# A change to a kernel

A Trainium2 kernel in raw Bass. Each change is traced through the code before it is run; then its result is given, and at the end why.

## The inputs

From the reference program:

~~~python
D_MODEL = 1024
BATCH = 1
SEQ = 512
DEPTH = 1
SSD_HEADDIM = 64
SSD_HEADS = 24
SSD_INNER = SSD_HEADS * SSD_HEADDIM
SSD_GROUPS = 4
SSD_STATE = 128
SSD_CONV = 5
SSD_CHUNK = 128
SSD_BC = 2 * SSD_GROUPS * SSD_STATE
XBC_DIM = SSD_INNER + SSD_BC
S5_GROUP = 16
S5_WIDTH = 768
S5_GROUPS = S5_WIDTH // S5_GROUP
S5_STATE = 64
N_BRANCHES = 2
IN_COLS = SSD_INNER + XBC_DIM + 2 * SSD_HEADS + S5_WIDTH + N_BRANCHES * D_MODEL
SPLITS = (SSD_INNER, SSD_INNER + XBC_DIM, SSD_INNER + XBC_DIM + 2 * SSD_HEADS,
          SSD_INNER + XBC_DIM + 2 * SSD_HEADS + S5_WIDTH)
N_EXPERTS = 16
EXPERT_FF = 2816
CAPACITY_FACTOR = 2
DEEPNORM_ALPHA = (2.0 * DEPTH) ** 0.25
DEEPNORM_BETA = (8.0 * DEPTH) ** -0.25
LN_EPS = 1e-5
RMS_EPS = 1e-5
F32 = jnp.float32
kernel_name = "hybrid_ssd_s5_ec_moe_deepnorm"
~~~

The reference program's inputs, by name, type and shape:

~~~text
x: float32 [1, 512, 1024]
w_in: float32 [1, 1024, 6960]
conv_w: float32 [1, 5, 2560]
conv_b: float32 [1, 2560]
ssd_a_log_f: float32 [1, 24]
ssd_a_log_b: float32 [1, 24]
ssd_dt_bias_f: float32 [1, 24]
ssd_dt_bias_b: float32 [1, 24]
ssd_d: float32 [1, 24]
ssd_norm_g: float32 [1, 1536]
w_out_ssd: float32 [1, 1536, 1024]
s5_a_re_f: float32 [1, 48, 64]
s5_a_im_f: float32 [1, 48, 64]
s5_log_step_f: float32 [1, 48]
s5_a_re_b: float32 [1, 48, 64]
s5_a_im_b: float32 [1, 48, 64]
s5_log_step_b: float32 [1, 48]
s5_b_re: float32 [1, 48, 64, 16]
s5_b_im: float32 [1, 48, 64, 16]
s5_c_re: float32 [1, 48, 16, 64]
s5_c_im: float32 [1, 48, 16, 64]
s5_d: float32 [1, 768]
w_glu_a: float32 [1, 768, 1024]
w_glu_b: float32 [1, 768, 1024]
w_o: float32 [1, 1024, 1024]
ln1_g: float32 [1, 1024]
ln1_b: float32 [1, 1024]
w_router: float32 [1, 1024, 16]
w_e1: float32 [1, 16, 1024, 2816]
w_e3: float32 [1, 16, 1024, 2816]
w_e2: float32 [1, 16, 2816, 1024]
ln2_g: float32 [1, 1024]
ln2_b: float32 [1, 1024]
~~~

## The kernel

This version passes the check below. Parts that the changes do not touch are left out, as marked.

~~~python
from contextlib import ExitStack
import numpy as np
import concourse.bass as bass
from concourse import mybir
F32 = mybir.dt.float32
ALU = mybir.AluOpType
ACT = mybir.ActivationFunctionType
AX = mybir.AxisListType
P = 128
D_MODEL, SEQ = 1024, 512
KT = D_MODEL // P
TT = SEQ // P
HEADS, HEADDIM, GROUPS = 24, 64, 4
HG = HEADS // GROUPS
GI = HG * HEADDIM
INNER = HEADS * HEADDIM
XBC = INNER + 2 * GROUPS * P
CONV = 5
S5_W, S5_K, S5_P = 768, 16, 64
S5_G = S5_W // S5_K
GP = S5_G // 2
# ... lines 22 to 49 left out
class Space:
    def __init__(self, arena, at, end):
        self.arena, self.at, self.end = arena, at, end
    def take(self, *shape, parts=P):
        n = int(np.prod(shape))
        v = self.arena[0:parts, self.at:self.at + n]
        self.at += n
        assert self.at <= self.end, (self.at, self.end)
        if len(shape) > 1:
            names = "abcdef"[:len(shape)]
            v = v.rearrange(f"p ({' '.join(names)}) -> p {' '.join(names)}", **dict(zip(names, shape)))
        return v
# ... lines 62 to 106 left out
def encoder(nc, A, out):
# ... lines 108 to 113 left out
    FIRST_Z = FIRST_XBC + XBC // 512
# ... lines 115 to 119 left out
    FIRST_MIX = FIRST_Z + GROUPS
    NW = 2
# ... lines 122 to 128 left out
    with ExitStack() as ctx:
        WORDS = 57040
        arena = ctx.enter_context(nc.sbuf_tensor("arena", [P, WORDS], F32))
        ps = ctx.enter_context(nc.psum_tensor("ps", [P, 8, 512], F32))
        def sem(name):
            return ctx.enter_context(nc.semaphore(name))
# ... lines 135 to 148 left out
        wring = Space(arena, W0, WORDS).take(NW, KT, 512)
# ... lines 150 to 152 left out
        top = W0 - router_words - S5_W // P * SEQ - INNER // P * SEQ
        H = Space(arena, top, W0)
        yT = H.take(INNER // P, SEQ)
        s5_end = H.at
        ysT = H.take(S5_W // P, SEQ)
        w_r, logit_rows = H.take(2, KT, EXPERTS), H.take(2, EXPERTS)
        uT = ysT
        S = Space(arena, R.at, s5_end)
# ... lines 161 to 172 left out
        small = S.take(31, 2, GP)
# ... lines 174 to 195 left out
        S = Space(arena, R.at, top)
# ... lines 197 to 210 left out
        S = Space(arena, S.at, top)
        dmat, emat, gmat = S.take(2, HG, P), S.take(HG, P), S.take(2, HG, P)
        S = Space(arena, S2.at - 4 * SEQ, top)
        diff_f, diff_b = S.take(HG, P), S.take(HG, P)
        bc_prod = S.take(SEQ)
        cum_rows = S.take(2, 2, HG, P)
        state_bank = (2, 3)
        S = Space(arena, late_at, top)
        small_at = S.at
        mix = S.take(TT, D_MODEL)
        mixT = S.take(2, KT, P)
        mix_end = S.at
        aside_at = S.at
        x_res = S.take(TT, D_MODEL)
        lnrow = S.take(2, D_MODEL)
        h = S.take(TT, D_MODEL)
        stats, mv = S.take(2, 6), S.take(TT, 4)
        hT = S.take(KT, P)
        ring_at = S.at
# ... lines 230 to 236 stand in the diff
        acc = x_res
        ASIDE = 7
        unit_place, unit_behind = ring_places(unit_size, ring_at, WORDS, {ASIDE: aside_at})
        S = Space(arena, small_at, mix_end)
        slot_no = S.take(CAP)
        aff, slotv = S.take(TT, EXPERTS), S.take(TT, EXPERTS)
        S3 = Space(arena, S.at, small_at + D_MODEL)
# ... lines 244 to 249 left out
        over = Space(arena, S3.at, mix_end).take(TT, 2, EXPERTS)
        hid = S.take(FF)
        sel, selg = S.take(TT, 2, CAP), S.take(TT, 2, CAP)
        selgT = S.take(TT, P)
# ... lines 254 to 263 stand in the diff
        var_ready std_ready h_ready xres_loaded ln_loaded hT_ps hT_copied wr_loaded logit_ps max_ready
        rexp_done aff_ready affT_ps late_consts threshold_ready threshold_ps over_ready slot_ps wr_scaled rows_ps
        sel_ready xin_ps xin_copied
# ... lines 267 to 270 left out
        slice_loaded = [sem(f"slice_loaded_{i}") for i in range(NW)]
# ... lines 272 to 276 left out
        for i, (which, p, j) in enumerate(GROUPS_E):
# ... lines 278 to 283 left out
            elif which == 2 and j == BLOCKS - 1:
# ... lines 285 to 292 left out
        def _(sp):
            for c in range(TT):
                sp.dma_start(x_nat[:, c], A["x"][0][P * c:P * c + P]).then_inc(x_loaded[c], 16)
            def released(i):
                if i < FIRST_GATE:
                    return (s.u_ps, U_SLICES[i + 1]) if i < 3 else (s.dt_ps, 1)
                if i < FIRST_XBC:
                    return s.gate_ps, TT * (i - FIRST_GATE + 1)
                if i < FIRST_Z:
# ... lines 302 to 311 stand in the diff
                    if i >= NW:
                        sp.wait_ge(*released(i - NW))
                    src = w_rows[name].rearrange("(k p) n -> p k n", p=P)[:, k0:k0 + nk, c0:c0 + w]
                    sp.dma_start(wring[:, i % NW, 0:nk, 0:w], src).then_inc(slice_loaded[i % NW], 16)
            def toeplitz_blocks(q):
                sp.wait_ge(s.toep_built, q + 1)
                sp.dma_start(toep_dram.rearrange("(g j) w -> j g w", j=2 * S5_K)[:, QB * q:QB * q + QB, :],
                             toep.rearrange("p g i k -> p g (i k)")).then_inc(s.toep_stored, 16)
                sp.wait_ge(s.toep_stored, 16 * (q + 1))
                for b in range(2):
                    for t in range(T):
# ... lines 323 to 325 left out
                        sp.dma_start(M[r0:r0 + S5_K, QB * q:QB * q + QB, b * T * S5_K:(b + 1) * T * S5_K], src).then_inc(s.toep_loaded, 16)
            def y_to_dram(q):
                sp.wait_ge(s.y5_copied, q + 1)
                for b in range(2):
                    for t in range(T):
                        r0 = b * T * S5_K + t * S5_K
                        dst = y_dram.rearrange("(g b k) t c -> b t k g c", b=2, k=S5_K)[b, t, :, QB * q:QB * q + QB, :]
                        sp.dma_start(dst, y5[r0:r0 + S5_K].rearrange("p (g c) -> p g c", g=QB)).then_inc(s.y5_stored, 16)
            slices(0, FIRST_GATE + 1)
            sp.dma_start(w_r[:, 0], A["w_router"][0].rearrange("(k p) e -> p k e", p=P)).then_inc(s.wr_loaded, 16)
            sp.wait_ge(s.u_stored, 16 * (S5_W // P))
            for b in range(2):
                for t in range(T):
                    r0 = b * T * S5_K + t * S5_K
                    sp.dma_start(U[r0:r0 + S5_K], u_dram.rearrange("(g b j) s c -> b s j g c", b=2, j=S5_K)[b, t]).then_inc(s.u_loaded, 16)
            slices(FIRST_GATE + 1, FIRST_GATE + 2)
            sp.wait_ge(s.m_cleared, 1)
# ... lines 343 to 352 left out
            sp.wait_ge(s.y5_stored, 16 * 2 * T * NQ)
            sp.wait_ge(s.g_stored, 16 * GATES)
            sp.wait_ge(s.cum_stored, 16)
            for i in range(GROUPS * TT):
                g, c = divmod(i, TT)
                if i >= 2:
                    sp.wait_ge(s.diff_ready, i - 1)
                rows = cum_dram[:, HEADS * c + HG * g:HEADS * c + HG * g + HG, :].rearrange("d h q -> d (h q)")
                sp.dma_start(cum_rows[:, i % 2].rearrange("p d h q -> p d (h q)"), rows.partition_broadcast(P)).then_inc(cum_loaded[i % 2], 16)
# ... lines 362 to 365 left out
            sp.wait_ge(s.gate_ready, (GROUPS - 1) * TT)
            sp.dma_start(ty5, y_dram.rearrange("(n p) t c -> p n (t c)", p=P)).then_inc(s.yT5_loaded, 16)
            slices(FIRST_MIX + 1, FIRST_MIX + 2)
            sp.wait_ge(s.yt_copied, 3 * GROUPS * TT)
            sp.wait_ge(s.g_stored, 16 * GATES)
            for half in range(2):
                for j in range(2):
                    sp.dma_start(sg[:, half, j], g_dram[2 * half + j]).then_inc(s.sg_loaded, 16)
# ... lines 374 to 379 stand in the diff
            sp.wait_ge(s.mix_ready, 2 * TT)
            for u, n_ in enumerate(unit_size):
                which, p, j = GROUPS_E[u // 2]
                rows = (256 * j, 2) if which < 2 else (BANKS[j][0], BANKS[j][1] // P)
                if u == ASIDE:
                    sp.wait_ge(s.h_ready, TT)
                elif unit_place[u] + n_ > W0 - router_words and unit_behind[u] is None:
                    sp.wait_ge(s.wo_ps, 2 * TT)
                    sp.wait_ge(s.max_ready, TT)
                freed = [v for v in (unit_behind[u], u - LANDINGS) if v is not None and v >= 0]
                if freed:
                    sp.wait_ge(*unit_released[max(freed)])
                if u < 2 * BY_ROWS:
                    for e in range(2):
                        src = w_e[which][2 * p + e][rows[0]:rows[0] + P * rows[1]].rearrange("(p k) d -> k p d", k=rows[1])[u % 2]
                        at = unit_place[u] + FF * e
                        sp.dma_start(arena[:, at:at + FF], src).then_inc(unit_loaded[u % LANDINGS], 16)
                else:
                    src = w_e[which][2 * p + u % 2][rows[0]:rows[0] + P * rows[1]].rearrange("(p k) d -> p (k d)", k=rows[1])
                    sp.dma_start(arena[:, unit_place[u]:unit_place[u] + n_], src).then_inc(unit_loaded[u % LANDINGS], 16)
            for c in range(TT):
                sp.wait_ge(*((s.ln2_ready, c + 1) if c < TT - 1 else (s.ln2_last, 1)))
                sp.dma_start(out[0][P * c:P * c + P], acc[:, c, :]).then_inc(s.out_stored, 16)
            sp.wait_ge(s.out_stored, 16 * TT)
        def state_maps(eng, n, tmp, q):
            if q >= 1:
                eng.wait_ge(s.in_ready, q)
            gs = slice(QB * q, QB * q + QB)
            tmp = [x.rearrange("p (g i k) -> p g i k", g=QB, k=S5_K) for x in tmp]
            for d in range(2):
# ... lines 410 to 420 left out
                else:
                    ins.then_inc(s.w_ready, 1)
                    eng.wait_ge(s.w_ready, q + 1)
                    n.wait()
        @block.gpsimd
        def _(pool):
# ... lines 427 to 529 left out
            pool.wait_ge(s.yT5_loaded, 16)
            for k in range(S5_W // P):
                pool.tensor_copy(ysT[:, k, :].rearrange("p (c s) -> p c s", s=T),
                                 ty5[:, k, :].rearrange("p (s c) -> p c s", s=T)).then_inc(s.ysT_ready, 1)
# ... lines 534 to 540 left out
            for c in range(TT - 1):
                pool.wait_ge(s.ln2_scaled, c + 1)
                pool.tensor_tensor(acc[:, c, :], acc[:, c, :], lnrow[:, 1, :], ALU.add).then_inc(s.ln2_ready, 1)
        @block.scalar
        def _(act):
            n = Steps(act, s.act_step)
            def f(out, in_, func, **kw):
                return act.activation(out, in_, func, **kw)
# ... lines 549 to 564 left out
            for d, side in enumerate("fb"):
                c = slice(d * HEADS, (d + 1) * HEADS)
                act.dma_start(dt_bias[:, c], A["ssd_dt_bias_" + side][0].partition_broadcast(P)).then_inc(s.broadcasts_loaded, 16)
                act.dma_start(a_neg[:, c], A["ssd_a_log_" + side][0].partition_broadcast(P)).then_inc(s.broadcasts_loaded, 16)
            act.dma_start(d_row, A["ssd_d"][0].partition_broadcast(P)).then_inc(s.broadcasts_loaded, 16)
            for r, name in enumerate(("s5_b_re", "s5_b_im")):
# ... lines 571 to 581 stand in the diff
                  ACT.Copy).then_inc(s.u_copied, 1)
                act.wait_ge(s.u_copied, c + 1)
                act.dma_start(u_dram[P * c:P * (c + 1)], uT[:, c, :].rearrange("p (s c) -> p s c", s=T)).then_inc(s.u_stored, 16)
                if c == 3:
                    act.wait_ge(s.rot_angle, 1)
                    f(rot_flat[1], ang, ACT.Sin)
                    f(ang_half, ang, ACT.Sin, scale=0.5).then_inc(s.rot_sin, 1)
            act.wait_ge(s.dt_abs, 1)
            f(w_end[:, :, :], w_end[:, :, :], ACT.Exp, scale=-1.0).then_inc(s.dt_exp, 1)
            act.wait_ge(s.dt_exp, 1)
            f(w_end[:, :, :], w_end[:, :, :], ACT.Ln, bias=ones[:, 0:1]).then_inc(s.dt_ln, 1)
            act.wait_ge(s.broadcasts_loaded, 80)
            f(a_neg, a_neg, ACT.Exp).then_inc(s.dt_ln, 1)
            def input_blocks(q):
                act.wait_ge(s.w_ready, q + 1)
# ... lines 597 to 605 left out
                r.then_inc(s.in_ready, 1)
            def output_blocks(q):
                act.wait_ge(s.v_ready, q + 1)
                if q >= 2:
                    act.wait_ge(s.y5_ps, q - 1)
# ... lines 611 to 615 left out
                r.then_inc(s.bd_ready, 1)
            def gate(t, bank):
                act.wait_ge(s.gate_ps, t + 1)
                if t >= 1:
                    act.wait_ge(s.g_stored, 16 * t)
                f(gstage, ps[:, bank, :], ACT.Sigmoid).then_inc(s.gate_copied, 1)
                act.wait_ge(s.gate_copied, t + 1)
                act.dma_start(g_dram[t // TT, :, t % TT, :], gstage).then_inc(s.g_stored, 16)
            def first_channels(t, bank):
                act.wait_ge(s.gate_ps, t + 1)
                f(xraw0[:, t - GATES, 2:2 + SEQ], ps[:, bank, :], ACT.Copy).then_inc(s.gate_copied, 1)
# ... lines 627 to 638 left out
            H = HEADS
# ... lines 640 to 711 left out
            def z_gate(g, c):
                act.wait_ge(s.z_ps, g * TT + c + 1)
                if g >= 2 and c == 0:
                    act.wait_ge(s.gate_ready, (g - 1) * TT)
                f(zg[g % 2][:, c, :], ps[:, int(g * TT + c == 1), 0:GI], ACT.Silu).then_inc(s.z_silu, 1)
# ... lines 717 to 719 left out
            def dt_matrix(i):
                g, c = divmod(i, TT)
                if i >= 2:
                    act.wait_ge(s.g_ready, i - 1)
# ... lines 724 to 727 left out
            def root(i):
                act.wait_ge(s.gate_ready, i + 1)
                n.link(f(ty[:, 1], ty[:, 3], ACT.Square, accum_out=rms[:, i % 2, 0:1]))
                f(rms[:, i % 2, 1:2], rms[:, i % 2, 0:1], ACT.Sqrt, scale=1.0 / GI, bias=eps_col).then_inc(s.rms_sqrt, 1)
            def y_copied(i):
                g, c = divmod(i, TT)
                act.wait_ge(s.yt_ps, i + 1)
                for j in range(3):
                    f(yT[:, 3 * g + j, P * c:P * c + P], ps[:, 1, P * j:P * (j + 1)], ACT.Copy,
                      scale=norm_g[:, 3 * g + j:3 * g + j + 1]).then_inc(s.yt_copied, 1)
# ... lines 738 to 746 left out
            for i in range(GROUPS * TT):
                g, c = divmod(i, TT)
                if i + 2 < GROUPS * TT:
                    decays(i + 2)
                if i + 3 < GROUPS * TT:
                    dt_matrix(i + 3)
                if i >= 1:
                    y_copied(i - 1)
                root(i)
# ... lines 756 to 769 stand in the diff
                    if c >= 2:
                        act.wait_ge(s.wo_ps, 2 * (c - 1))
                    f(mixT[:, c % 2, 4 * j:4 * j + 4, :].rearrange("p a b -> p (a b)"), ps[:, 2 * j, :], ACT.Copy).then_inc(s.mixT_copied, 1)
# ... lines 773 to 775 left out
            def x_transposed(c):
                for j in range(2):
# ... lines 778 to 780 left out
                    f(hT[:, 4 * j:4 * j + 4, :].rearrange("p a b -> p (a b)"), ps[:, x_bank(c, j), :], ACT.Copy).then_inc(s.hT_copied, 1)
            def exponents(c):
                act.wait_ge(s.max_ready, c + 1)
                f(ex_t[:, c, :], logit[:, c, :], ACT.Exp, scale=-1.0, bias=sm[:, 0, c:c + 1], accum_out=sm[:, 1, c:c + 1]).then_inc(s.rexp_done, 1)
# ... lines 785 to 795 left out
            def token_columns(p):
                for j in range(2):
                    act.wait_ge(s.xin_ps, 2 * p + j + 2)
                    f(xin[:, 4 * j:4 * j + 4, :].rearrange("p a b -> p (a b)"), ps[:, j, :], ACT.Copy).then_inc(s.xin_copied, 1)
            def first_token_columns():
                for i, (bank, k0, k1) in enumerate(((6, 0, 2), (7, 2, 4), (6, 4, KT))):
                    act.wait_ge(s.xin_ps, i + 1)
                    f(xin[:, k0:k1, :].rearrange("p a b -> p (a b)"), ps[:, bank, 0:P * (k1 - k0)], ACT.Copy).then_inc(s.xin_copied, 1)
# ... lines 804 to 807 left out
            def hidden_columns(p, banks):
                for i in banks:
                    c0, w = BANKS[i]
                    act.wait_ge(s.hidT_ps, 6 * p + i + 1)
                    f(hid[:, c0:c0 + w], ps[:, i, 0:w], ACT.Copy).then_inc(s.hidT_copied, 1)
            def expert_rows(p):
                for j in range(2 if p + 1 < PAIRS else 1):
# ... lines 815 to 817 left out
                    f(ye[:, 512 * j:512 * j + 512], ps[:, 6 + j, :], ACT.Copy).then_inc(s.ye_copied, 1)
            first_token_columns()
            for p in range(PAIRS):
                gated(p)
                hidden_columns(p, range(6))
                if p == 0:
                    act.wait_ge(s.up_ps, 12)
                    for i, name in enumerate(("ln2_g", "ln2_b")):
                        act.dma_start(lnrow[:, i, :], A[name][0].partition_broadcast(P)).then_inc(s.ln_loaded, 16)
                act.wait_ge(s.selT_ps, p + 1)
                f(selgT.rearrange("p a b -> p (a b)"), ps[:, 2, :], ACT.Copy).then_inc(s.selT_copied, 1)
# ... lines 829 to 831 left out
            for c in range(TT):
                act.wait_ge(s.ln2_var, c + 1)
                f(mv[:, c, 2:3], mv[:, c, 1:2], ACT.Sqrt, bias=eps_col).then_inc(s.ln2_std, 1)
                if c < TT - 1:
                    act.wait_ge(s.ln2_rows, 2 * c + 2)
                    act.wait_ge(s.ln2_scale, c + 1)
                    f(acc[:, c, :], acc[:, c, :], ACT.Copy, scale=mv[:, c, 3:4]).then_inc(s.ln2_scaled, 1)
        @block.tensor
        def _(pe):
            def mm(out, lhsT, rhs, a, z):
                return pe.matmul(out, lhsT, rhs, start=a, stop=z)
            used = [0]
            def slice_wait():
                i = used[0]
# ... lines 846 to 856 stand in the diff
                pe.wait_ge(x_loaded[c], 16)
                if i >= 2:
                    pe.wait_ge(s.xT_copied, i - 1)
# ... lines 860 to 862 left out
            def parameters_transposed():
                pe.wait_ge(s.params_loaded, 16 * PARAMS)
                pe.wait_ge(s.ls_filled, 1)
# ... lines 866 to 874 left out
            for i in range(S5_W // P):
                if i in U_SLICES:
                    w, i0 = slice_wait(), i
# ... lines 878 to 884 left out
            w = slice_wait()
# ... lines 886 to 888 left out
            r.then_inc(s.dt_ps, 1)
            gate_w = [None]
            def gate(t, bank):
                if t % TT == 0:
                    gate_w[0] = slice_wait()
# ... lines 894 to 896 left out
                r.then_inc(s.gate_ps, 1)
            def first_channels(t, bank):
                if t == GATES:
                    gate_w[0] = slice_wait()
# ... lines 901 to 912 left out
            H = HEADS
# ... lines 914 to 1005 left out
            def z_tile(g, c, w):
                t = g * TT + c
                if t >= 2:
                    pe.wait_ge(s.z_silu, t)
# ... lines 1010 to 1012 left out
            def added_states(g, j):
                for d, c in ((0, j), (1, TT - 1 - j)):
# ... lines 1015 to 1018 left out
                    mm(ps[:, state_bank[d], 0:GI], bn[:, c, P * g:P * g + P], xw[:, d, :], True, True).then_inc(s.st_ps, 1)
            def scores(i):
                g, c = divmod(i, TT)
                if i >= 1:
                    pe.wait_ge(s.g_ready, i)
# ... lines 1024 to 1028 left out
                mm(ps[:, 4, 0:P], bT[:, g, q], cT[:, g, q], True, True).then_inc(s.cb_ps, 1)
            def y_products(i):
                g, c = divmod(i, TT)
                q = slice(P * c, P * c + P)
                pe.wait_ge(s.carried, 6 * (g + 1))
                if i >= 1:
                    pe.wait_ge(s.gate_ready, i)
                if c >= 1:
                    mm(ps[:, 6, 0:GI], cT[:, g, q], st[:, g % 2, 0, c - 1, :], True, True)
                if c < TT - 1:
                    mm(ps[:, 7, 0:GI], cT[:, g, q], st[:, g % 2, 1, c, :], True, True)
                pe.wait_ge(s.g_ready, i + 1)
                for j in range(HG):
                    h0 = GI * g + HEADDIM * j
                    r = mm(ps[:, 5, HEADDIM * j:HEADDIM * j + HEADDIM], gmat[:, i % 2, j, :], xs[:, c, h0:h0 + HEADDIM], True, True)
                r.then_inc(s.yd_ps, 1)
            def y_transposed(i):
                pe.wait_ge(s.yn_ready, i + 1)
                if i >= 1:
                    pe.wait_ge(s.yt_copied, 3 * i)
# ... lines 1049 to 1065 stand in the diff
            pe.wait_ge(s.silu_done, 17)
            pe.wait_ge(s.nat_copied, 16)
            scores(0)
            pe.wait_ge(s.silu_done, 20)
# ... lines 1070 to 1073 left out
            pe.wait_ge(s.z_silu, 2)
            scores(1)
            for i in range(GROUPS * TT):
                g, c = divmod(i, TT)
                y_products(i)
                if i + 2 < GROUPS * TT:
                    scores(i + 2)
                if g + 1 < GROUPS and c < TT - 1:
                    added_states(g + 1, c)
                if i >= 1:
                    y_transposed(i - 1)
                if i + Z_AHEAD < GROUPS * TT:
                    if (i + Z_AHEAD) % TT == 0:
                        w = slice_wait()
                    z_tile(*divmod(i + Z_AHEAD, TT), w)
                else:
# ... lines 1090 to 1115 stand in the diff
                    for k in range(4):
                        kk = 4 * j + k
                        r = pe.transpose(ps[:, 2 * j, P * k:P * k + P], mix[:, c, P * kk:P * kk + P], ident)
                    r.then_inc(s.mixT_ps, 1)
            def out_product(c, between, late):
                pe.wait_ge(s.mixT_copied, 2 * (c + 1))
                if c == 1:
                    pe.wait_ge(s.mix_read, 4 * TT)
                if c >= 2:
                    pe.wait_ge(s.wo_read, 2 * (c - 1))
                for j in range(2):
                    if c == 0:
                        w_o.append(slice_wait())
                    for k in range(KT):
                        r = mm(ps[:, o_bank[c % 2][j], :], mixT[:, c % 2, k, :], w_o[j][:, k, :], k == 0, k == KT - 1)
# ... lines 1131 to 1135 left out
            def x_transposed(c, j):
# ... lines 1137 to 1141 left out
                for k in range(4):
                    kk = 4 * j + k
# ... lines 1144 to 1303 left out
        def _(dve):
            n = Steps(dve, s.dve_step)
            tt, ts, stt = dve.tensor_tensor, dve.tensor_scalar, dve.scalar_tensor_tensor
            def reduce_phase(out, x, k, tmp, ready=None):
                n.link(ts(k, x, 1.0 / TWO_PI, ROUND, ALU.mult, ALU.add))
                n.link(ts(k, k, -ROUND, None, ALU.add))
                n.link(stt(tmp, k, -PI_1, x, ALU.mult, ALU.add))
                n.link(stt(out, k, -PI_2, tmp, ALU.mult, ALU.add))
                n.link(stt(tmp, k, -PI_3, out, ALU.mult, ALU.add))
                r = ts(out, tmp, PI_LIM, -PI_LIM, ALU.min, ALU.max)
                if ready is None:
                    n.link(r)
                else:
                    r.then_inc(ready, 1)
                    dve.wait_ge(ready, 1)
# ... lines 1319 to 1325 left out
            def maps(q):
                gs = slice(QB * q, QB * q + QB)
                if q >= 1:
                    dve.wait_ge(s.v_ready, q)
                if q >= 2:
                    dve.wait_ge(s.toep_ps, q - 1)
                    dve.wait_ge(s.bd_ready, q - 1)
                tv = [x.rearrange("p g c -> p (g c)")[:, 0:QB * 80].rearrange("p (g i k) -> p g i k", g=QB, k=S5_K) for x in (zr, zi, t1, t2)]
                for d in range(2):
# ... lines 1335 to 1346 left out
                    else:
                        ins.then_inc(s.v_ready, 1)
                        n.wait()
                        dve.wait_ge(s.v_ready, q + 1)
# ... lines 1351 to 1358 left out
            r.then_inc(s.ls_filled, 1)
# ... lines 1360 to 1367 left out
            n.done(tt(eye2, ident[0:32, 0:16], ident[0:32, 16:32], ALU.add))
            dve.tensor_copy(par.rearrange("p a b c -> p (a b c)"), ps[:, 4, 0:6 * GP]).then_inc(s.par_ready, 1)
            dve.wait_ge(s.par_ready, 1)
            n.wait()
            n.done(tt(d_diag, first(eye2, GP), last(d_col, S5_K), ALU.mult))
# ... lines 1373 to 1387 stand in the diff
            n.done(tt(v(17), v(16), v(14), ALU.subtract))
            n.done(tt(v(18), v(13), v(5), ALU.mult))
            n.done(tt(v(19), v(13), v(15), ALU.mult))
            tt(v(20), a_re, a_re, ALU.mult)
            n.link(tt(v(21), a_im, a_im, ALU.mult))
            n.link(tt(v(22), v(20), v(21), ALU.add))
# ... lines 1394 to 1396 left out
            cmul(v(25), v(26), v(17), v(18), a_re, v(24), [small[:, 27 + i] for i in range(4)])
# ... lines 1398 to 1401 left out
            tb = [vc.rearrange("p a b c d e -> p (a b c d e)")[:, GP * S5_K * i:GP * S5_K * (i + 1)].rearrange("p (g k) -> p g k", g=GP)
# ... lines 1403 to 1500 left out
            half = CONV // 2
# ... lines 1502 to 1542 left out
            def mixing_matrix(i):
# ... lines 1544 to 1555 left out
                tt(o, o, dmat[:, i % 2], ALU.mult).then_inc(s.g_ready, 1)
# ... lines 1557 to 1571 left out
            for i in range(GROUPS * TT):
# ... lines 1573 to 1588 left out
                for y in terms:
                    n.link(tt(y0, y0, y, ALU.add))
                y = ps[:, 5, 0:GI]
                n.link(tt(y, y, y0, ALU.add))
                dve.wait_ge(s.z_silu, g * TT + c + 1)
                tt(ty[:, 3], y, zg[g % 2][:, c], ALU.mult).then_inc(s.gate_ready, 1)
                if i + 2 < GROUPS * TT:
                    mixing_matrix(i + 2)
                if i + 3 < GROUPS * TT:
                    decay_exponents(i + 3)
# ... lines 1599 to 1623 stand in the diff
                n.wait()
                dve.bn_aggr(mv[:, c, 0:2], stats).then_inc(ready, 1)
            def centred(x, out, c):
                n.link(stt(out, x, mv[:, c, 0:1], lnrow[:, 0, :], ALU.subtract, ALU.mult))
            def normed(out, c):
                return stt(out, out, mv[:, c, 3:4], lnrow[:, 1, :], ALU.mult, ALU.add)
            def residual(c, j):
                dve.wait_ge(s.wo_ps, 2 * c + j + 1)
                stt(x_res[:, c, 512 * j:512 * j + 512], x_res[:, c, 512 * j:512 * j + 512], ALPHA,
                    ps[:, o_bank[c % 2][j], :], ALU.mult, ALU.add).then_inc(s.wo_read, 1)
            def logits(c):
                lg = logit[:, c, :]
                dve.wait_ge(s.logit_ps, c + 1)
                n.link(stt(lg, logit_rows[:, 0, :], mv[:, c, 0:1], ps[:, 5, EXPERTS * c:EXPERTS * c + EXPERTS], ALU.mult, ALU.subtract))
                n.link(stt(lg, lg, mv[:, c, 3:4], logit_rows[:, 1, :], ALU.mult, ALU.subtract))
# ... lines 1639 to 1753 left out
~~~

## The check

Each version is built for the chip and then run in the instruction-level simulator with its race detector on. The run must end, and the outputs must be finite and agree with the reference within bounds. A version can fail by a data race, a semaphore race, a deadlock, NaN or inf, wrong values, a read of memory that it has not written, or a refusal by the build. The simulator fills memory that was never written with NaN and refuses most reads of bytes that still belong to an earlier tile.

## Change 1, to the kernel above

~~~diff
--- before.py
+++ after.py
@@ -230,7 +230,37 @@
         sg = S.take(2, 2, TT, 512)
         sg_u = S.take(TT, 512)
         tmix = S.take(512)
-        m_bank = ((2, 3, 0, 4), (1, 5, 6, 7))
+        m_bank = (2, 3, 0, 4)
+        product_banks = (1, 5, 6, 7, 2, 3, 0, 4)
+        HALF, GK, OK = SEQ // 2, 3, 6
+        S = Space(arena, ring_at + 11640, top)
+        lhs_glu = S.take(4, GK, HALF)
+        rhs_glu = S.take(4, GK, HALF)
+        rhs_out = [S.take(OK, HALF) for _ in range(2)]
+        flat_rest = lambda x, rest: x.rearrange(rest)[:, OK * HALF:OK * HALF + 2 * HALF].rearrange("p (t w) -> p t w", t=2)
+        with_sixth = S.take(2, HALF)
+        with_fifth, one = flat_rest(mixT, "p a k t -> p (a k t)"), flat_rest(lnrow, "p a d -> p (a d)")
+        rhs_out += [mixT.rearrange("p a k t -> p (a k t)")[:, 0:OK * HALF].rearrange("p (k t) -> p k t", k=OK),
+                    lnrow.rearrange("p a d -> p (a d)")[:, 0:OK * HALF].rearrange("p (k t) -> p k t", k=OK)]
+        S = Space(arena, ring_at - TT * D_MODEL - 2 * 6 - TT * 4 - KT * P, ring_at)
+        lhs_out = [S.take(OK, HALF) for _ in range(2)] + [yT[:, 0:OK, HALF:SEQ], S.take(OK, HALF)]
+        terms_at = lambda m, k: 2 * k if m == 1 else 8 + 4 * (m - 1) + k
+        mix_at = lambda m, n: n if m == 0 else TT + 7 * (m - 1) + n
+        sums_at = lambda m, n: 7 * (m - 1) + n
+        mix_slice = lambda m: FIRST_MIX + m + (m > 2)
+        def factors(m):
+            y, nk, w = (yT, OK, [wring[:, (mix_slice(m) + j) % NW, 0:OK] for j in range(2)]) if m % 3 == 2 else (
+                ysT, GK, [wring[:, mix_slice(m) % NW, GK * j:GK * j + GK] for j in range(2)])
+            a = [[y[:, nk * k:nk * k + nk, HALF * r:HALF * r + HALF] for k in range(2)] for r in range(2)]
+            b = [[w[k][:, :, HALF * q:HALF * q + HALF] for q in range(2)] for k in range(2)]
+            return a, b
+        P1, P5, P6, P7, P2, P3, P4 = range(7)
+        def product(m, x):
+            return ps[:, product_banks[(7 * (m - 1) + x) % 8], :].rearrange("p (t w) -> p t w", t=2)
+        def quarter(buf, r, q):
+            return buf[:, 2 * r:2 * r + 2, HALF * q:HALF * q + HALF]
+        quarters = ((1, 1), (0, 0), (0, 1), (1, 0))
+        quarter_product = (P7, P2, P3, P4)
         def x_bank(c, j):
             return 0 if c == TT - 1 and j else 1
         o_bank = ((3, 4), (6, 7))
@@ -254,10 +284,10 @@
         xin = S.take(KT, P)
         ye = hT.rearrange("p a b -> p (a b)")
         names = """b_loaded params_loaded broadcasts_loaded consts_ready xT_ps xT_copied vec_ps u_ps u_copied u_stored u_loaded
-        dt_ps dt_abs dt_exp dt_ln da_ready seg_ps seg_exp ls_filled step_exp lr_ready tanh_done theta_ready
-        sin_done v_ready w_ready rot_angle rot_sin rot_ready gate_ps gate_copied g_stored sg_loaded bd_ready in_ready
+        dt_ps dt_abs dt_exp dt_ln da_ready seg_ps seg_exp ls_filled step_exp exponent_ready tanh_sin_done
+        v_ready w_ready rot_angle rot_sin rot_ready gate_ps gate_copied g_stored sg_loaded bd_ready in_ready
         toep_ps toep_copied toep_built toep_stored toep_loaded wT_ps wT_copied F_ps par_ready conv_tap sel_built
-        tab_ready X_ready y5_ps y5_copied y5_stored yT5_loaded ysT_ready slice_used dve_step act_step
+        tab_ready X_ready y5_ps y5_copied y5_stored yT5_loaded ysT_ready terms_ready quarter_sums one_copied dve_step act_step
         pool_step m_cleared maps_cleared xbc_ps xbc_raw conv_done silu_done nat_ps nat_copied z_ps z_silu
         xw_ready st_ps carried cb_ps diff_min segm_exp diff_ready cum_stored dmat_ready bc_ready g_ready yd_ps gate_ready rms_sqrt
         yn_ready yt_ps yt_copied mix_ps mix_sig mix_read glu_done mix_ready mixT_ps mixT_copied wo_ps wo_read
@@ -302,10 +332,14 @@
                     return (s.xbc_ps, 4 * (i - FIRST_XBC)) if i > FIRST_XBC else (s.gate_ps, FILLS)
                 if i < FIRST_MIX:
                     return s.z_ps, TT * (i - FIRST_Z + 1)
+                if i == FIRST_MIX:
+                    return s.mix_ps, TT
                 half, j = divmod(i - FIRST_MIX, 4)
+                m = 3 * half + min(j, 2)
                 if j == 2:
-                    return s.slice_used, half + 1
-                return s.mix_ps, TT * (3 * half + min(j + 1, 3))
+                    return s.mix_ps, mix_at(m, 4)
+                sp.wait_ge(s.terms_ready, terms_at(m, 4))
+                return s.mix_ps, mix_at(m, 6)
             def slices(i0, i1):
                 for i in range(i0, i1):
                     name, k0, nk, c0, w = SL[i]
@@ -374,6 +408,7 @@
             slices(FIRST_MIX + 2, len(SL))
             sp.wait_ge(s.mix_ps, 1)
             sp.dma_start(x_res, A["x"][0].rearrange("(t p) d -> p t d", p=P)).then_inc(s.xres_loaded, 16)
+            sp.wait_ge(s.mix_ready, TT + 3)
             for i, name in enumerate(("ln1_g", "ln1_b")):
                 sp.dma_start(lnrow[:, i, :], A[name][0].partition_broadcast(P)).then_inc(s.ln_loaded, 16)
             w_e = [A["w_e1"][0], A["w_e3"][0], A["w_e2"][0]]
@@ -571,11 +606,11 @@
                 act.dma_start(b_raw[:, r], A[name][0].rearrange("(g b) p k -> (b p) g k", b=2)).then_inc(s.b_loaded, 16)
             act.wait_ge(s.par_ready, 1)
             f(small[:, 0], par[:, :, 2, :], ACT.Exp).then_inc(s.step_exp, 1)
-            act.wait_ge(s.lr_ready, 1)
-            f(small[:, 3], small[:, 1], ACT.Tanh, scale=0.5).then_inc(s.tanh_done, 1)
-            act.wait_ge(s.theta_ready, 1)
+            act.wait_ge(s.exponent_ready, 1)
+            f(small[:, 3], small[:, 1], ACT.Tanh, scale=0.5).then_inc(s.tanh_sin_done, 1)
+            act.wait_ge(s.exponent_ready, 2)
             f(small[:, 5], small[:, 4], ACT.Sin)
-            f(small[:, 6], small[:, 4], ACT.Sin, scale=0.5).then_inc(s.sin_done, 1)
+            f(small[:, 6], small[:, 4], ACT.Sin, scale=0.5).then_inc(s.tanh_sin_done, 1)
             for c in range(S5_W // P):
                 act.wait_ge(s.u_ps, c + 1)
                 f(uT[:, c, :].rearrange("p (s c) -> p c s", s=T), ps[:, c % 2, :].rearrange("p (c s) -> p c s", s=T),
@@ -756,14 +791,23 @@
                 if i + Z_AHEAD < GROUPS * TT:
                     z_gate(*divmod(i + Z_AHEAD, TT))
             y_copied(GROUPS * TT - 1)
-            for half in range(2):
-                m = 3 * half
-                for c in range(TT):
-                    act.wait_ge(s.mix_ps, TT * m + c + 1)
-                    if half:
-                        act.wait_ge(s.mix_read, TT)
-                        act.wait_ge(s.glu_done, TT)
-                    f(sg_u[:, c, :], ps[:, m_bank[m % 2][c], :], ACT.Sigmoid).then_inc(s.mix_sig, 1)
+            for c in range(TT):
+                act.wait_ge(s.mix_ps, c + 1)
+                f(sg_u[:, c, :], ps[:, m_bank[c], :], ACT.Sigmoid).then_inc(s.mix_sig, 1)
+            def first_product_copied(m):
+                act.wait_ge(s.mix_ps, mix_at(m, 1))
+                if m >= 2:
+                    act.wait_ge(s.quarter_sums, sums_at(m - 1, 5))
+                f(one, product(m, P1), ACT.Copy).then_inc(s.one_copied, 1)
+            for m in range(1, 4):
+                first_product_copied(m)
+            act.wait_ge(s.mix_read, TT)
+            act.wait_ge(s.glu_done, TT)
+            for i, x in enumerate(quarter_product):
+                act.wait_ge(s.quarter_sums, sums_at(3, 4 + i))
+                f(quarter(sg_u, *quarters[i]), product(3, x), ACT.Sigmoid).then_inc(s.mix_sig, 1)
+            for m in range(4, 6):
+                first_product_copied(m)
             def mix_transposed(c):
                 for j in range(2):
                     act.wait_ge(s.mixT_ps, 2 * c + j + 1)
@@ -846,11 +890,6 @@
                 pe.wait_ge(slice_loaded[i % NW], 16 * (i // NW + 1))
                 used[0] += 1
                 return wring[:, i % NW]
-            def before(m, c):
-                sigmoids, products = (0, 3), (1, 2, 4, 5)
-                if m in sigmoids:
-                    return s.mix_sig, sigmoids.index(m) * TT + c + 1
-                return s.mix_read, products.index(m) * TT + c + 1
             pe.wait_ge(s.consts_ready, 7)
             for i in range(2 * TT):
                 c, j = divmod(i, 2)
@@ -1049,17 +1088,49 @@
                 for j in range(3):
                     r = pe.transpose(ps[:, 1, P * j:P * (j + 1)], ty[:, 4, P * j:P * j + P], ident)
                 r.then_inc(s.yt_ps, 1)
-            nk = 6
             mix_w = []
-            def mix_tile(m, half, c, w):
-                lhs, halves = (yT, 2) if m % 3 == 2 else (ysT, 1)
-                for kk in range(nk):
-                    r = mm(ps[:, m_bank[m % 2][c], :], lhs[:, nk * half + kk, P * c:P * c + P], w[:, kk, :],
-                           half == 0 and kk == 0, half == halves - 1 and kk == nk - 1)
-                if half == halves - 1:
-                    r.then_inc(s.mix_ps, 1)
-                elif c == TT - 1:
-                    r.then_inc(s.slice_used, 1)
+            def mix_tile(c, w):
+                for kk in range(2 * GK):
+                    r = mm(ps[:, m_bank[c], :], ysT[:, kk, P * c:P * c + P], w[:, kk, :], kk == 0, kk == 2 * GK - 1)
+                r.then_inc(s.mix_ps, 1)
+            def taken(m, i):
+                if m == 0:
+                    return s.mix_sig, i + 1
+                return (s.mix_sig, TT + i + 1) if m == 3 else (s.mix_read, TT * (1, 2, 4, 5).index(m) + i + 1)
+            def mix_product(m, x, lhs, rhs):
+                n = lhs.shape[1]
+                for t in range(2):
+                    for k in range(n):
+                        r = mm(product(m, x)[:, t, :], lhs[:, k, P * t:P * t + P], rhs[:, k, :], k == 0, k == n - 1)
+                r.then_inc(s.mix_ps, 1)
+            def mix_products(m):
+                a, b = factors(m)
+                sa, tb = (lhs_out, rhs_out) if m % 3 == 2 else ([lhs_glu[:, j] for j in range(4)], [rhs_glu[:, j] for j in range(4)])
+                slice_wait()
+                if m >= 2:
+                    pe.wait_ge(*taken(max(m - 2, 0), 3))
+                mix_product(m, P1, a[0][0], b[0][0])
+                pe.wait_ge(s.terms_ready, terms_at(m, 1))
+                if m >= 2:
+                    pe.wait_ge(s.one_copied, m - 1)
+                mix_product(m, P5, sa[0], tb[0])
+                pe.wait_ge(s.terms_ready, terms_at(m, 2))
+                if m >= 2:
+                    pe.wait_ge(s.quarter_sums, sums_at(m - 1, 2))
+                mix_product(m, P6, sa[1], tb[1])
+                pe.wait_ge(s.terms_ready, terms_at(m, 3))
+                mix_product(m, P7, sa[2], tb[2])
+                if m % 3 == 2:
+                    slice_wait()
+                pe.wait_ge(*taken(m - 1, 0))
+                mix_product(m, P2, a[0][1], b[1][0])
+                pe.wait_ge(*taken(m - 1, 1))
+                if m == 1:
+                    pe.wait_ge(s.terms_ready, 7)
+                mix_product(m, P3, sa[3], b[1][1])
+                pe.wait_ge(s.terms_ready, terms_at(m, 4))
+                pe.wait_ge(*taken(m - 1, 2))
+                mix_product(m, P4, a[1][1], tb[3])
             w = slice_wait()
             pe.wait_ge(s.xbc_raw, 16)
             z_tile(0, 0, w)
@@ -1090,26 +1161,21 @@
                     if c == TT - 2:
                         pe.wait_ge(s.ysT_ready, S5_W // P)
                         mix_w.append(slice_wait())
-                    mix_tile(0, 0, c - (TT - 2), mix_w[0])
-            for m in range(6):
-                if m == 0:
-                    pe.wait_ge(s.z_silu, GROUPS * TT)
-                    pe.wait_ge(s.g_ready, GROUPS * TT)
-                if m == 1:
-                    y_transposed(GROUPS * TT - 1)
-                    pe.wait_ge(s.yt_copied, 3 * GROUPS * TT)
-                    pe.wait_ge(s.gate_ready, GROUPS * TT)
-                for half in range(2 if m % 3 == 2 else 1):
-                    w = slice_wait() if m else mix_w[0]
-                    for c in range(0 if m else 2, TT):
-                        if half == 0 and m >= 2:
-                            pe.wait_ge(*before(m - 2, c))
-                        mix_tile(m, half, c, w)
+                    mix_tile(c - (TT - 2), mix_w[0])
+            pe.wait_ge(s.z_silu, GROUPS * TT)
+            pe.wait_ge(s.g_ready, GROUPS * TT)
+            for c in range(2, TT):
+                mix_tile(c, mix_w[0])
+            y_transposed(GROUPS * TT - 1)
+            pe.wait_ge(s.yt_copied, 3 * GROUPS * TT)
+            pe.wait_ge(s.gate_ready, GROUPS * TT)
+            for m in range(1, 6):
+                mix_products(m)
             w_o = []
             def mix_transposed(c):
-                pe.wait_ge(s.mix_ready, TT + c + 1)
+                pe.wait_ge(s.mix_ready, TT + (3 if c < 2 else 4))
                 if c == 0:
-                    pe.wait_ge(*before(4, TT - 1))
+                    pe.wait_ge(s.one_copied, 5)
                 else:
                     pe.wait_ge(s.mixT_copied, 2 * c)
                 for j in range(2):
@@ -1373,15 +1439,15 @@
             a_re, a_im = par[:, :, 0, :], par[:, :, 1, :]
             v = lambda i: small[:, i]
             dve.wait_ge(s.step_exp, 1)
-            tt(v(1), a_re, v(0), ALU.mult).then_inc(s.lr_ready, 1)
+            tt(v(1), a_re, v(0), ALU.mult).then_inc(s.exponent_ready, 1)
             n.link(tt(v(2), a_im, v(0), ALU.mult))
-            reduce_phase(v(4), v(2), v(7), v(8), s.theta_ready)
-            dve.wait_ge(s.tanh_done, 1)
+            reduce_phase(v(4), v(2), v(7), v(8), s.exponent_ready)
+            dve.wait_ge(s.tanh_sin_done, 1)
             n.link(ts(v(10), v(3), -1.0, 1.0, ALU.mult, ALU.add))
             n.link(dve.reciprocal(v(11), v(10)))
             n.link(stt(v(12), v(3), 2.0, v(11), ALU.mult, ALU.mult))
             n.link(ts(v(13), v(12), 1.0, None, ALU.add))
-            dve.wait_ge(s.sin_done, 1)
+            dve.wait_ge(s.tanh_sin_done, 2)
             n.link(stt(v(14), v(6), 2.0, v(6), ALU.mult, ALU.mult))
             n.link(ts(v(15), v(14), -1.0, 1.0, ALU.mult, ALU.add))
             n.link(tt(v(16), v(12), v(15), ALU.mult))
@@ -1599,25 +1665,88 @@
                 if more:
                     carry(g + 1, c)
             normalized(GROUPS * TT - 1)
-            dve.wait_ge(s.sg_loaded, 64)
-            for hf in range(2):
-                cs = slice(512 * hf, 512 * hf + 512)
-                for c in range(TT):
-                    o = mix[:, c, cs]
-                    dve.wait_ge(s.mix_ps, TT * (3 * hf + 1) + c + 1)
-                    dve.wait_ge(s.mix_sig, TT * hf + c + 1)
-                    tt(o, ps[:, m_bank[(3 * hf + 1) % 2][c], :], sg_u[:, c, :], ALU.mult).then_inc(s.mix_read, 1)
-                    dve.wait_ge(s.mix_read, 2 * TT * hf + c + 1)
-                    tt(o, o, sg[:, hf, 1, c, :], ALU.mult).then_inc(s.glu_done, 1)
-                for c in range(TT):
-                    o = mix[:, c, cs]
-                    dve.wait_ge(s.mix_ps, TT * (3 * hf + 2) + c + 1)
-                    if hf or c:
-                        dve.wait_ge(s.mix_ready, TT * hf + c)
-                    tt(tmix, ps[:, m_bank[(3 * hf + 2) % 2][c], :], sg[:, hf, 0, c, :], ALU.mult).then_inc(s.mix_read, 1)
-                    dve.wait_ge(s.mix_read, TT * (2 * hf + 1) + c + 1)
-                    dve.wait_ge(s.glu_done, TT * hf + c + 1)
-                    tt(o, o, tmix, ALU.add).then_inc(s.mix_ready, 1)
+            def lhs_term(m, k):
+                (a11, a12), (a21, a22) = factors(m)[0]
+                t = lhs_out if m % 3 == 2 else [lhs_glu[:, j] for j in range(4)]
+                x, y, op = ((a21, a22, ALU.add), (t[0], a11, ALU.subtract), (a11, a21, ALU.subtract), (a12, t[1], ALU.subtract))[k]
+                if k:
+                    dve.wait_ge(s.terms_ready, 2 * k if m == 1 else 8 + k)
+                tt(t[k], x, y, op).then_inc(s.terms_ready, 1)
+            def rhs_term(m, k):
+                (b11, b12), (b21, b22) = factors(m)[1]
+                t = rhs_out if m % 3 == 2 else [rhs_glu[:, j] for j in range(4)]
+                x, y = ((b12, b11), (b22, t[0]), (b22, b12), (b21, t[1]))[k]
+                i = mix_slice(m) + (1 if m % 3 == 2 and k else 0)
+                dve.wait_ge(slice_loaded[i % NW], 16 * (i // NW + 1))
+                if k:
+                    dve.wait_ge(s.terms_ready, terms_at(m, k))
+                tt(t[k], x, y, ALU.subtract).then_inc(s.terms_ready, 1)
+            def first_sums(m):
+                dve.wait_ge(s.one_copied, m)
+                dve.wait_ge(s.mix_ps, mix_at(m, 1 + P6))
+                tt(with_sixth, one, product(m, P6), ALU.add).then_inc(s.quarter_sums, 1)
+                dve.wait_ge(s.quarter_sums, sums_at(m, 1))
+                tt(with_fifth, with_sixth, product(m, P5), ALU.add).then_inc(s.quarter_sums, 1)
+                dve.wait_ge(s.mix_ps, mix_at(m, 1 + P7))
+                dve.wait_ge(s.quarter_sums, sums_at(m, 2))
+                tt(with_sixth, with_sixth, product(m, P7), ALU.add).then_inc(s.quarter_sums, 1)
+                dve.wait_ge(s.quarter_sums, sums_at(m, 3))
+                tt(product(m, P7), product(m, P7), with_fifth, ALU.add).then_inc(s.quarter_sums, 1)
+                dve.wait_ge(s.quarter_sums, sums_at(m, 4))
+            def last_sum(m, i):
+                x = quarter_product[i]
+                dve.wait_ge(s.mix_ps, mix_at(m, 1 + x))
+                tt(product(m, x), product(m, x), (one, with_fifth, with_sixth)[i - 1], ALU.add).then_inc(s.quarter_sums, 1)
+                dve.wait_ge(s.quarter_sums, sums_at(m, 4 + i))
+            def taken(m, i):
+                if m % 3 == 0:
+                    return
+                hf, o = m // 3, quarter(mix[:, :, 512 * (m // 3):512 * (m // 3) + 512], *quarters[i])
+                y = product(m, quarter_product[i])
+                if m % 3 == 1:
+                    dve.wait_ge(s.mix_sig, TT if not hf else TT + i + 1)
+                    tt(o, y, quarter(sg_u, *quarters[i]), ALU.mult).then_inc(s.mix_read, 1)
+                    dve.wait_ge(s.mix_read, 2 * TT * hf + i + 1)
+                    tt(o, o, quarter(sg[:, hf, 1], *quarters[i]), ALU.mult).then_inc(s.glu_done, 1)
+                else:
+                    if hf or i:
+                        dve.wait_ge(s.mix_ready, TT * hf + i)
+                    t = tmix.rearrange("p (t w) -> p t w", t=2)
+                    tt(t, y, quarter(sg[:, hf, 0], *quarters[i]), ALU.mult).then_inc(s.mix_read, 1)
+                    dve.wait_ge(s.mix_read, TT * (2 * hf + 1) + i + 1)
+                    dve.wait_ge(s.glu_done, TT * hf + i + 1)
+                    tt(o, o, t, ALU.add).then_inc(s.mix_ready, 1)
+            dve.wait_ge(s.ysT_ready, S5_W // P)
+            for k in range(4):
+                lhs_term(1, k)
+                rhs_term(1, k)
+            dve.wait_ge(s.yt_copied, 3 * GROUPS * TT)
+            for k in range(4):
+                lhs_term(2, k)
+            for m in range(1, 6):
+                first_sums(m)
+                if m == 1:
+                    dve.wait_ge(s.sg_loaded, 64)
+                taken(m, 0)
+                last_sum(m, 1)
+                taken(m, 1)
+                if m in (1, 4):
+                    rhs_term(m + 1, 0)
+                if m == 3:
+                    for k in range(3):
+                        rhs_term(4, k)
+                last_sum(m, 2)
+                taken(m, 2)
+                if m == 2:
+                    for k in range(4):
+                        rhs_term(3, k)
+                last_sum(m, 3)
+                taken(m, 3)
+                if m in (1, 4):
+                    for k in range(1, 4):
+                        rhs_term(m + 1, k)
+                if m == 3:
+                    rhs_term(4, 3)
             def moments(x, c, ready):
                 for j in range(2):
                     n.done(dve.bn_stats(stats[:, j, :], x[:, 512 * j:512 * j + 512]))
~~~

### Trace

1. Hunks in order.
   - Allocation: `product_banks`; `lhs_glu`, `rhs_glu`, `rhs_out`, `lhs_out`. `rhs_out[2]` and `with_fifth` alias `mixT`. `rhs_out[3]` and `one` alias `lnrow`. `lhs_out` overlays `h`, `stats`, `mv` and part of `hT`.
   - Semaphore names: `exponent_ready` replaces two, `tanh_sin_done` replaces two; `terms_ready`, `quarter_sums`, `one_copied` are new.
   - SP: new `released` values; a `mix_ready` wait before the `lnrow` loads.
   - ACT: merged step waits; sigmoids of m=0 by tile and m=3 by quarter; `first_product_copied`.
   - PE: `before` removed; seven products per m (Strassen-Winograd form); `mix_transposed` waits.
   - DVE: merged waits; term, sum and `taken` code.

2. Does merging `lr_ready` and `theta_ready` break anything? `tt(v(1), ...)` makes `exponent_ready` 1, and the last operation of `reduce_phase` makes it 2. Inside `reduce_phase`, `dve.wait_ge(ready, 1)` is now met by the first increment, so it no longer covers v(4). The printed DVE lines after it read v(3), v(10), v(11), v(12) until `tanh_sin_done` 2. ACT reads v(4) only after `exponent_ready` 2, and `tanh_sin_done` 2 follows that read. The DVE increments come from one queue, which the Trainium skill's tensor page calls strict FIFO, with a linked operation between them. The Tanh wait of 1 is met by v(1) and its completion count by Tanh. This closes.

3. Counts of `mix_ps`: m=0 gives 4; `mix_at(1,1)`=5, `mix_at(1,7)`=11, `mix_at(2,6)`=17, `mix_at(5,7)`=4+28+7=39. `P1, P5, P6, P7, P2, P3, P4 = range(7)`, so P3 is 5 and P4 is 6, in PE issue order.

4. Counts of `terms_ready`: m=1 alternates lhs and rhs to 8; `lhs_term(2, k)` gives 12; rhs terms give 13..16 (m=2), 17..20, 21..24, 25..28. `terms_at(2,1)`=13 and `terms_at(5,4)`=28 agree. P3 of m=1 needs `sa[3]`, which is count 7, and that wait is printed.

5. Are ring slots released too early? The first slice of m=2 is FIRST_MIX+2; j=2 gives `mix_at(2,4)`=15, P7 done. The last term reading that slice is k=2, `b22 - b12`, and P7 waited for `terms_at(2,3)`. FIRST_MIX+3 waits for terms 16 and mix 17, covering P2, P3 and term k=3. FIRST_MIX+4 gives m=3, FIRST_MIX+5 gives m=4, FIRST_MIX+7 gives m=5 with terms 28 and `mix_at(5,6)`=38. All readers of each slice are covered.

6. PSUM banks. m=1: P1..P4 in issue order use 1,5,6,7,2,3,0; the last three wait for `mix_sig` 1, 2, 3, matching `m_bank` 2,3,0. m=2 uses 4,1,5,6,7,2,3: bank 4 waits for `mix_sig` 4, bank 1 for `one_copied` 1, bank 5 for `quarter_sums` 2, bank 6 for the same (P6 was read at 1), bank 7 for `taken(1,0)`, banks 2 and 3 for `taken(1,1)` and `(1,2)`. m=5 starts at index 28: 2,3,0,4,1,5,6. The following transposes use 0 and 2: bank 2 is freed by `one_copied` 5, and bank 0 (P6) was read before the `mix_ready` they await. Output banks 3 and 4 held P5 and P7, both read by then; banks 6 and 7 wait for `mix_read` 16. No bank is left open.

7. Are term buffers overwritten while the PE reads them? `rhs_term(4, 0..2)` comes after `last_sum(3, 1)`, which waited for P2, so P5, P6 and P7 have read them. `rhs_term(4, 3)` follows `last_sum(3, 3)`, which waited for P4. `rhs_term(3, k)` overwrites the buffers of m=1, whose products are all finished. Matmuls complete in program order per the Trainium skill's tensor-engine page, so these counts are sound. `one` is rewritten after `sums_at(m-1, 5)`, exactly after `last_sum(m-1, 1)` read it.

8. Could waits form a cycle? `rhs_term(3, k)` sits before `last_sum(2, 3)` and needs slice FIRST_MIX+4, released at `mix_at(2,4)`; PE gets there without that DVE work. `rhs_term(5, 1)` needs FIRST_MIX+7, released at terms 24 and `mix_at(4,6)`, both reached before `last_sum(4, 3)`. ACT waits for `glu_done` 4 before m=3 sigmoids, supplied by `taken(1, 3)`. `lhs_term(2, k)` waits for `yt_copied` 48, supplied before PE enters m=1. No cycle appears.

9. Now the aliases at the end. `rhs_out[3]` is `lnrow` words 0..1535. It is written by `rhs_term(5, 3)` and read by the last product, `mix_product(m, P4, a[1][1], tb[3])`, with m=5. The `lnrow` load is `sp.wait_ge(s.mix_ready, TT + 3)` followed by `sp.dma_start(lnrow[:, i, :], ...)`. Which product does 7 cover? m=2 gives 1..4; m=5 gives 5 after `taken(5, 0)` (P7), 6 after `taken(5, 1)` (P2), 7 after `taken(5, 2)` (P3), 8 after `taken(5, 3)` (P4). Thus 7 proves only that P3 is done: `last_sum(5, 2)` waits for `mix_at(5, 6)`=38, while P4 is count 39.

10. Does another SP wait cover P4? The preceding `slices(FIRST_MIX + 2, len(SL))` ends with the second output slice, whose release is `terms_at(5, 4)`=28 and `mix_at(5, 6)`=38. Then come `mix_ps` 1 and the `x_res` load; that load has no relation to P4. None reaches 39. P4's own waits, terms 28 and `mix_read` 15, can be met well before, yet nothing tells SP that its 12 matmuls finished. ln1_g writes words 0..1023 and ln1_b words 1024..2047, both overlapping the stationary-side partner `rhs[:, k, :]` that P4 streams. The read and the DMA write are unordered.

11. Is `one` (words 1536..2047) also exposed? Its last reader is `last_sum(5, 1)`, before 7, so only the P4 operand is exposed. `with_fifth` and `rhs_out[2]` in `mixT` are rewritten after a transpose that follows P4 on the PE and after `mix_ready` 7, which is later than `last_sum(5, 2)`; that one closes. `lhs_out[3]`'s overlap with `stats` and `mv` closes because DVE waits for 39 in `last_sum(5, 3)` before the moments. The base address before `sg` is left out, so the remaining placement is not judged.

12. Weighing: counts, banks, slots and waits elsewhere hold. The one open pair is the `lnrow` DMA against P4 of m=5, off by one quarter. Real timing may hide it, since DVE needs several operations between P3 and count 7, but no semaphore orders it, and a race detector should report it. The forecast is a data race.

Verdict before the run: it fails with a data race (chance of passing: 13 in 100).

### Result

The version failed with a data race.

~~~text
RaceCondition: Single-core race (core 0)
WRITE(arena) without proper synchronization with prior op READ(arena) which is PE instruction #1567, but this WRITE is only synchronized with PE instructions through #1560. The current op is SDMA packets on HWDGE queue of SP (qSPDynamicHW) engines 0,1,2,3,4,5,6,7,8,9,10,11,12,13,14,15 (#164 on engine 0).
Prior Instruction I-4424 :  PE Matmult out=[dt.float32@ps_set+3328:[[4096, 128], [1, 256]]] in=[dt.float32@arena_set+10369:[[57040, 128], [1, 256]], dt.float32@arena_set+42800:[[57040, 128], [1, 128]]] start_tensor_calc=True stop_tensor_calc=False tile_size=(128, 128) tile_position=(0, 0) 
Current Instruction I-288 :  SP DMACopy wait:S[mix_ready]>=7 out=[dt.float32@arena_set+10369:[[57040, 128], [1, 1024]]] in=[dt.float32@in_ln1_g_set:[[0, 128], [1, 1024]]] queue=qSPDynamicHW mode=Copy oob_is_err=True cce_op=AluOpType.bypass single_packet=False ant_dge_precooked=True  update:S[ln_loaded]+=16
~~~

## Trying a fix

Steps 9 and 10 found it. PE #1567 is P4 of m=5, in bank 6 (`ps` 3328), reading `rhs_out[3]` at 10369. I-288 writes ln1_g there after `mix_ready` 7, which orders only through #1560. SP must also wait for `mix_ps` 39; 7 still guards `one`.

~~~diff
--- before.py
+++ after.py
@@ -410,4 +410,5 @@
             sp.dma_start(x_res, A["x"][0].rearrange("(t p) d -> p t d", p=P)).then_inc(s.xres_loaded, 16)
             sp.wait_ge(s.mix_ready, TT + 3)
+            sp.wait_ge(s.mix_ps, mix_at(5, 7))
             for i, name in enumerate(("ln1_g", "ln1_b")):
                 sp.dma_start(lnrow[:, i, :], A[name][0].partition_broadcast(P)).then_inc(s.ln_loaded, 16)
~~~

`mix_at(5, 7)` is 39, the last increment of `mix_ps`, attached to P4's final matmul, so both `lnrow` loads follow its reads. P4 needs nothing from these loads, so no cycle arises, and no space or count changes. The other `TT + 3` wait, in `mix_transposed`, covers the two quarters of rows 0 and 1. The remaining risk is a second race in left-out code that this one hid. Chance of passing: 85 in 100.

The patched version passed the check.

The pass confirms that the reported race is gone and that no second one shows; the patched version was not run on a chip. The patch cures the fault and gives up only the overlap of the two `lnrow` loads with P4. "SP must also wait for `mix_ps` 39" is too strong: raising the existing wait to `mix_ready` 8 would order P4 as well, since `last_sum(5, 3)` waits for 39 first.

## Why change 1 failed

The code and the message give the same cause: `mix_ready` 7 proves only what was finished before the DVE operation that made it. That is P3 of m=5 and the products before it on the PE, not P4. Before the change no mix product read `lnrow`, so its load did not have to wait for the last of them. On a chip nothing in the failing code orders the DMA behind P4 either, so P4 could read LayerNorm parameters. Whether timing hides this is not run.

The trace in hindsight. The forecast was right. Step 9 decided it, and step 10 correctly excluded the other SP waits. One number in step 10 is false: "`mix_read` 15". `pe.wait_ge(*taken(m - 1, 2))` with m=5 gives 4 × 2 + 2 + 1 = 11; the finding does not depend on it. The words "stationary-side partner" in step 10 are loose: `rhs[:, k, :]` is the moving operand, which P4 streams, as the step goes on to say. Step 11 left the base address before `sg` unjudged because those lines are left out. The pass of the patched version supports the closings in steps 5 to 8 for the simulator, since the patch adds only one SP wait.

To carry over. When scratch is overlaid on a buffer that a DMA later fills, find the last instruction of each engine that reads or writes the scratch. Check that what the DMA waits for implies that each of them has finished, and not only the one before it.
